# A change to a kernel

A Trainium2 kernel in raw Bass. Each change is traced through the code before it is run; then its result is given, and at the end why.

## The inputs

From the reference program:

~~~python
D_MODEL = 1024
BATCH = 1
SEQ = 256
DEPTH = 1
MEM_LEN = 256
BLOCK = 128
WINDOW = 128
EPS = 1e-6
DA_HEADS = 8
DA_HEAD_DIM = 64
DA_V_DIM = 2 * DA_HEAD_DIM
WA_HEADS = 16
WA_KV_HEADS = 4
WA_HEAD_DIM = 64
XA_HEADS = 4
XA_HEAD_DIM = 256
N_BRANCH = 3
DA_QK_W = DA_HEADS * 2 * DA_HEAD_DIM
DA_V_W = DA_HEADS * DA_V_DIM
WA_Q_W = WA_HEADS * WA_HEAD_DIM
WA_KV_W = WA_KV_HEADS * WA_HEAD_DIM
XA_W = XA_HEADS * XA_HEAD_DIM
GATE_W = N_BRANCH * D_MODEL
IN_WIDTHS = (DA_QK_W, DA_QK_W, DA_V_W, WA_Q_W, WA_KV_W, WA_KV_W, XA_W, GATE_W)
IN_W = sum(IN_WIDTHS)
N_EXPERTS = 16
EC_FACTOR = 2
D_EXPERT = 2048
LAMBDA_STD = 0.1
DEPTH_2 = 2
N_MIXERS = 2
HEAD_DIM = 64
N_HEADS = D_MODEL // HEAD_DIM
MIX_WIDTH = N_HEADS * HEAD_DIM
N_KV_A = max(1, N_HEADS // 8)
N_KV_B = max(1, N_HEADS // 4)
MOBA_BLOCK = 256
MOBA_TOPK = 3
MOBA_Q_CHUNK = 16
ROPE_THETA = 10000.0
NORM_EPS = 1e-5
NEG = -1e30
N_LAYERS_A = (DEPTH_2 + 1) // 2
N_LAYERS_B = DEPTH_2 // 2
DEPTH_3 = 2
D_FF = 2816
def setup_inputs(seed=0):
    out = dict(first_inputs(seed))
    for name, value in second_inputs(seed + 1).items():
        if name != "x":
            out[name + "_2"] = value
    for name, value in third_inputs(seed + 2).items():
        if name != "x":
            out[name + "_3"] = value
    return out
def setup_inputs(seed=0):
    import zlib
    import numpy as np
    out = dict(_drawn_inputs(seed))
    spreads = {}
    factors = {'mem_norm_g': 2.672, 'da_lambda_k2': 4.067}
    for name, (base, spread) in spreads.items():
        noise = np.random.default_rng([zlib.crc32(name.encode()), seed]).standard_normal(out[name].shape)
        drawn = base * np.exp(spread * noise) if base else spread * noise
        out[name] = __import__('jax').numpy.asarray(drawn.astype(out[name].dtype))
    for name, factor in factors.items():
        out[name] = (out[name] * factor).astype(out[name].dtype)
    return out
~~~

## The kernel

This version passes the check below. Parts that the changes do not touch are left out, as marked.

~~~python
from contextlib import ExitStack
import numpy as np
import concourse.bass as bass
from concourse import mybir
F32 = mybir.dt.float32
FR = mybir.dt.float32r
ALU = mybir.AluOpType
ACT = mybir.ActivationFunctionType
AX = mybir.AxisListType
P = 128
T = 256
D = 1024
STOP = 99
U = 1024
PARTS = (0, 12, 32, 41)
SLOT_UNIT = {0: 32, 1: 34, 2: 36, 3: 38, 4: 0, 5: 2, 6: 4, 7: 6, 8: 8, 9: 10, 10: 28, 11: 30}
NSLOT = len(SLOT_UNIT)
BIG = 2048
VEC = {}
for _n, _c in (("attn_norm_g", 8), ("mem_norm_g", 8), ("ffn_norm_g", 8), ("final_norm_g", 8), ("norm_g_2", 16),
               ("final_g_2", 8), ("ln_g_3", 48), ("ln_b_3", 48), ("rwkv_mu_3", 48), ("rwkv_w0_3", 8),
               ("rwkv_a0_3", 8), ("rwkv_k_k_3", 8), ("rwkv_k_a_3", 8), ("rwkv_r_k_3", 8), ("sgu_b_in_3", 32),
               ("da_subln_g", 1)):
    VEC[_n] = (sum(c for _, c in VEC.values()), _c)
NVEC = sum(c for _, c in VEC.values())
def const_tables():
# ... lines 27 to 48 left out
    out["iota32"] = np.tile(np.arange(32), (P, 1))
# ... lines 50 to 60 left out
    out["reset"] = np.tile((np.arange(T) % 64 != 0) * 1.0, (P, 1))
# ... lines 62 to 70 left out
CT = {n: a.shape[1] for n, a in const_tables().items()}
LATE = [n for n in CT if n in ("low", "upp", "uppi", "eye64", "reset", "sel", "selt") or n[:2] in ("ml", "mu")]
EARLY = [n for n in CT if n not in LATE]
COFF = {}
# ... lines 75 to 79 left out
NCONST = sum(CT[n] for n in EARLY)
class Queue:
    def __init__(self, sem):
        self.sem = sem
        self.n = 0
        self.ops = []
        self.seen = {}
    def wait(self, toks):
        for t in toks:
            if t is None:
                continue
            if isinstance(t, list):
                self.wait(t)
                continue
            key, sem, v = t
            if self.seen.get(key, 0) < v:
                self.seen[key] = v
                self.ops.append(lambda e, sem=sem, v=v: e.wait_ge(sem, v))
    def do(self, fn, *toks, inc=True):
        self.wait(toks)
        if not inc:
            self.ops.append(fn)
            return None
        self.n += 1
        self.ops.append(lambda e, fn=fn: fn(e).then_inc(self.sem, 1))
        return (id(self), self.sem, self.n)
    def now(self):
        return (id(self), self.sem, self.n) if self.n else None
    def play(self, e):
        for op in self.ops:
            op(e)
def MM(o, l, r, start, stop, skip=False):
    return lambda e: e.matmul(o, l, r, start=start, stop=stop, skip_group_check=skip)
def TR(o, i, ident):
    return lambda e: e.transpose(o, i, ident)
def TT(o, a, b, op):
    return lambda e: e.tensor_tensor(o, a, b, op)
def TS(o, a, s1, s2, op0, op1=None):
    if op1 is None:
        return lambda e: e.tensor_scalar(o, a, s1, None, op0)
    return lambda e: e.tensor_scalar(o, a, s1, s2, op0, op1)
def STT(o, a, s, b, op0, op1):
    return lambda e: e.scalar_tensor_tensor(out=o, in0=a, scalar=s, in1=b, op0=op0, op1=op1)
def CP(o, i):
    return lambda e: e.tensor_copy(o, i)
def RCP(o, i):
    return lambda e: e.reciprocal(o, i)
def RED(o, i, op, neg=False):
    if neg:
        return lambda e: e.tensor_reduce(o, i, AX.X, op, negate=True)
    return lambda e: e.tensor_reduce(o, i, AX.X, op)
def AC(o, i, f, **kw):
    return lambda e: e.activation(o, i, f, **kw)
def build(nc, A, out):
    with ExitStack() as ctx:
        def sb(name, cols):
            return ctx.enter_context(nc.sbuf_tensor(name, [P, cols], F32))
        def sem(name):
            return ctx.enter_context(nc.semaphore(name))
        af, ar = [], []
        for i in range(len(PARTS) - 1):
            n = (PARTS[i + 1] - PARTS[i]) * U
            with nc.sbuf_tensor("af%d" % i, [P, n], F32) as a:
                pass
            af.append(a)
            ar.append(ctx.enter_context(nc.sbuf_tensor("ar%d" % i, [P, n], FR)))
        mem = dict(af=af, ar=ar, cst=sb("cst", NCONST), vec=sb("vec", NVEC), xw=sb("xw", 3 * 1024),
                   ptw=sb("ptw", 1024), tw=sb("tw", 4 * 512), sm=sb("sm", 1024),
                   ps=ctx.enter_context(nc.psum_tensor("ps", [P, 8, 512], F32)))
        sems = {n: sem(n) for n in ("s_pe", "s_dve", "s_act", "s_pool", "s_sp", "s_small", "s_small2", "s_out", "s_side")}
# ... lines 150 to 153 left out
        PE, DV, AT, PO, SP = queues
        blk = ctx.enter_context(nc.Block())
        @blk.sync
        def _(e):
            SP.play(e)
            e.wait_ge(sems["s_out"], n_out)
        @blk.tensor
        def _(e):
            PE.play(e)
        @blk.scalar
        def _(e):
            AT.play(e)
        @blk.vector
        def _(e):
            DV.play(e)
        @blk.gpsimd
        def _(e):
            PO.play(e)
def emit(nc, A, out, mem, sems, ld_sem, plan, seen_loads):
    if True:
        af, ar, cst, vec, xw, ptw, tw, sm, ps = (mem[n] for n in ("af", "ar", "cst", "vec", "xw", "ptw", "tw", "sm", "ps"))
        PE, DV, AT, PO, SP = (Queue(sems[n]) for n in ("s_pe", "s_dve", "s_act", "s_pool", "s_sp"))
# ... lines 176 to 178 left out
        def C(name):
            return (xw if name in LATE else cst)[:, COFF[name]:COFF[name] + CT[name]]
        def V(name, i=0):
            o = VEC[name][0] + i
            return vec[:, o:o + 1]
        def Vs(name, i, n):
            o = VEC[name][0] + i
            return vec[:, o:o + n]
        def units_of(tensors, u, n):
            i = 0
            while u >= PARTS[i + 1]:
                i += 1
            assert u + n <= PARTS[i + 1]
            return tensors[i][:, (u - PARTS[i]) * U:(u + n - PARTS[i]) * U]
        def unit_f(u, n):
            return units_of(af, u, n)
        def unit_r(u, n):
            return units_of(ar, u, n)
        def B(i, n=1):
            return unit_f(12 + 2 * i, 2 * n)
        def R(i, n=1):
            return unit_r(12 + 2 * i, 2 * n)
        WH = [unit_r(0, 2), unit_r(4, 2)]
        WL = [unit_r(2, 2), unit_r(6, 2)]
        XP = (unit_r(8, 2), unit_r(10, 2))
        def f_(ap):
            return ap.bitcast(F32)
        def F(ap, n=8):
            return ap.rearrange("p (f t) -> p f t", f=n)
        IDN = C("ident")
        bank_rel = [[] for _ in range(8)]
        class Banks:
            def __init__(self, ids):
                self.ids, self.i = ids, 0
            def get(self):
                b = self.ids[self.i % len(self.ids)]
                self.i += 1
                w = bank_rel[b]
                bank_rel[b] = []
                return b, w
        def free_bank(b, *toks):
            bank_rel[b] = list(toks)
# ... lines 221 to 227 left out
        def fill(parts):
            s = slots[slot_i[0] % len(slots)]
            slot_i[0] += 1
            SP.wait(slot_rel[s])
            slot_rel[s] = []
            base = unit_f(SLOT_UNIT[s], 2)
            for view, src in parts:
                def go(e, dst=view(base), src=src, q=ld_sem[s]):
                    e.dma_start(dst, src).then_inc(q, 16)
                SP.ops.append(go)
                ld_n[s] += 16
            return s, base, ("ld%d" % s, ld_sem[s], ld_n[s])
        def load(*parts):
            seen_loads.append(None)
            rq[0] += 1
            return fill(parts)
        def free_slot(s, *toks):
            slot_rel[s] = list(toks)
# ... lines 246 to 259 left out
        def split_load(n, *parts):
            i = rq[0]
            rq[0] += 1
            seen_loads.append((n, parts))
            if i not in issued:
                issue(i, n, parts)
            if plan is not None and i + 1 < len(plan) and plan[i + 1] is not None:
                issue(i + 1, *plan[i + 1])
            j, ends = issued.pop(i)
            return (WH[j][:, 0:n], WL[j][:, 0:n]), ends, j
        def fence():
            seen_loads.append(None)
            rq[0] += 1
        def bar():
            return [q.now() for q in (PE, DV, AT, PO) if q.now()]
        def small(dst, src, g=0):
            def go(e, dst=dst, src=src, q=sems[("s_small", "s_small2")[g]]):
                e.dma_start(dst, src).then_inc(q, 16)
            AT.ops.append(go)
            ldc[g] += 16
# ... lines 280 to 282 left out
        CONST = ("const", sems["s_small"], ldc[0])
        SINK = sm[:, 0:32]
        LAM = sm[:, 32:288].rearrange("p (a b) -> p a b", a=4)
# ... lines 286 to 291 left out
        NSINK = sm[:, 288:320]
        LV = sm[:, 320:328]
        ST = sm[:, 384:512].rearrange("p (r c) -> p r c", r=4)
        RSTD = sm[:, 512:768]
        SM2 = sm[:, 768:1024]
        DB = Banks([0, 1])
        KB = Banks([0, 1, 2, 3, 4, 5, 6, 7])
        def fmsum(src, n, bank, w, *toks):
            for f in range(n):
                t = PE.do(MM(ps[:, bank, 0:T], C("ones"), src[:, f, :], f == 0, f == n - 1),
                          *(w + list(toks) if f == 0 else ()), inc=f == n - 1)
            return t
        def rstd_of(src, tmp, eps, banks, *toks):
            t = AT.do(AC(tmp, src, ACT.Square), *toks)
            b, w = banks.get()
            t = fmsum(F(tmp), 8, b, w, t)
            t = DV.do(TS(RSTD, ps[:, b, 0:T], eps, None, ALU.add), t, AT.now())
            free_bank(b, t)
            t = AT.do(AC(RSTD, RSTD, ACT.Sqrt), t)
            return DV.do(RCP(RSTD, RSTD), t)
        def split(src, pair, k, *toks):
            hi, lo = (F(v, v.shape[1] // T)[:, k, :] for v in pair)
            a = AT.do(AC(hi, src, ACT.Copy), *toks)
            return [a, DV.do(TT(lo, src, f_(hi), ALU.subtract), a)]
        def rms(src, tmp, dst, eps, g, banks, *toks, pair=None, pair_w=()):
            t = rstd_of(src, tmp, eps, banks, *toks)
            r = []
            for f in range(8):
                d = DV.do(STT(F(dst)[:, f, :], F(src)[:, f, :], g(f), RSTD, ALU.mult, ALU.mult), t, PE.now())
                r.append([d] if pair is None else split(F(dst)[:, f, :], pair, f, d, list(pair_w)))
            return r
# ... lines 323 to 341 left out
        def MM3(o, left, right, start, stop, *toks, inc=False, skip=False):
            (lh, ll), (rh, rl) = left, right
            PE.do(MM(o, lh, rh, start, False, skip), *toks, inc=False)
            PE.do(MM(o, lh, rl, False, False, skip), inc=False)
            return PE.do(MM(o, ll, rh, False, stop, skip), inc=inc)
        def both(pair, fn):
            return fn(pair[0]), fn(pair[1])
        def rdy(ready, k):
            return ready[k] if isinstance(ready, tuple) else ready
        def fm(x, wl, evac, ready, banks):
            wp, ends, jb = wl
            wp = both(wp, k_)
# ... lines 354 to 364 left out
        def run(g):
            last = None
            for last in g:
                pass
            return last
        def k_(ap, k=8):
            return ap.rearrange("p (k n) -> p k n", k=k)
        def wk(src, c0, n=256):
            return (lambda s: k_(s[:, 0:8 * n]), src.rearrange("(k p) n -> p k n", p=P)[:, :, c0:c0 + n])
        def proj_fm(x, src, c0, ncols, evac, ready, banks):
            for c in range(0, ncols, 256):
                yield from fm(x, split_load(2048, wk(src, c0 + c)), lambda bk, t, c=c: evac(c // 256, bk, t), ready, banks)
        def proj_tm(x, src, c0, ncols, evac, ready, banks):
            for c in range(0, ncols, 256):
                n = min(256, ncols - c)
                wp, ends, j = split_load(8 * n, wk(src, c0 + c, n))
                v = both(wp, k_)
                b, w = banks.get()
                for h in range(2):
                    for tt in range(2):
                        for k in range(4 * h, 4 * h + 4):
                            t = MM3(ps[:, b, tt * n:(tt + 1) * n], both(x, lambda u: u[:, k, tt * P:(tt + 1) * P]),
                                    both(v, lambda u: u[:, k, :]), k == 0 and tt == 0, k == 7, w, rdy(ready, k), ends[h],
                                    inc=(tt == 1 and k % 4 == 3), skip=True)
                    wfree[j][h] = [t]
                    if h == 1:
                        free_bank(b, *evac(c, ps[:, b, 0:2 * n].rearrange("p (t n) -> p t n", t=2), t))
                    yield t
        def proj_dup(x, src, c0, nkv, evac, ready, banks):
            sv = src.rearrange("(k p) n -> p k n", p=P)
            for j0 in range(0, nkv, 2):
                def at(s, jj, d):
                    return s.rearrange("p (k j d e) -> p k j d e", k=8, j=2, d=2)[:, :, jj, d, :]
                parts = []
                for jj in range(2):
                    c = c0 + 64 * (j0 + jj)
                    for d in range(2):
                        parts.append((lambda s, d=d, jj=jj: at(s, jj, d), sv[:, :, c:c + 64]))
                yield from fm(x, split_load(2048, *parts), lambda bk, t, j0=j0: evac(j0 // 2, bk, t), ready, banks)
        def acc_fm(x, nk, src, evac, ready, banks4):
            bk = [banks4.get() for _ in range(4)]
            sv = src.rearrange("(k p) n -> p k n", p=P)
            for k0 in range(0, nk, 2):
                wp, ends, j = split_load(2048, (lambda q: k_(q, 2), sv[:, k0:k0 + 2, :]))
                v = both(wp, lambda u: k_(u, 2))
                for kk in range(2):
                    k = k0 + kk
                    for f in range(8):
                        b, w = bk[f // 2]
                        i = f % 2
                        t = MM3(ps[:, b, i * T:(i + 1) * T], both(v, lambda u: u[:, kk, f * P:(f + 1) * P]),
                                both(x, lambda u: u[:, k, :]), k == 0 and i == 0, k == nk - 1,
                                rdy(ready, k), w, ends[kk], inc=f == 7 or (k == nk - 1 and i == 1), skip=True)
                        if k == nk - 1 and i == 1:
                            free_bank(b, *evac(f // 2, ps[:, b, :].rearrange("p (i t) -> p i t", t=T), t))
                    wfree[j][kk] = [t]
                    yield t
        def cp_act(dst, scale=None):
            def f(j, bk, t):
                n = bk.shape[1]
                kw = {} if scale is None else {"scale": scale}
                return [AT.do(AC(dst[:, 2 * j:2 * j + n, :], bk, ACT.Copy, **kw), t)]
            return f
        def cp_tm(dst):
            def f(c, bk, t):
                return [AT.do(AC(dst[:, :, c:c + bk.shape[2]], bk, ACT.Copy), t)]
            return f
        def to_tm(src, dst, banks, *toks):
            r = []
            first = True
            for tt in range(2):
                for h in range(2):
                    b, w = banks.get()
                    for i in range(4):
                        f = 4 * h + i
                        t = PE.do(TR(ps[:, b, i * P:(i + 1) * P], src[:, f, tt * P:(tt + 1) * P], IDN),
                                  *((w, *toks) if i == 0 else ()), inc=i == 3)
                    q = DV if h else AT
                    o = dst[:, tt, h * 512:(h + 1) * 512]
                    fn = CP(o, ps[:, b, :]) if h else AC(o, ps[:, b, :], ACT.Copy)
                    t = q.do(fn, t)
                    free_bank(b, t)
                    r.append(t)
            return r
        def to_fm(src, evac, banks, *toks):
# ... lines 450 to 460 left out
            return r
        S2 = Banks([2])
        PT2 = Banks([4])
        OB = Banks([6, 7])
        xfree = [[], [], []]
        ptfree = [[]]
        def attention(units, ready, done):
            state = []
            def stage_a(i, u):
                X = xw[:, (i % 3) * 1024:(i % 3 + 1) * 1024].rearrange("p (m c) -> p m c", m=2)
                st = ST[:, i % 4, :]
                b0, w0 = S2.get()
                w0 = w0 + bank_rel[b0 + 1]
                for qt in range(2):
                    for m in range(2):
                        t = u["scores"](m, qt, ps[:, b0 + m, qt * T:(qt + 1) * T], [w0, ready, u.get("ready")] if m + qt == 0 else [], qt == 1 and m == 1)
                S = ps[:, b0:b0 + 2, :]
                wx = xfree[i % 3]
                if u["bias"] is None:
                    tx = DV.do(CP(X, S), t, wx)
                elif len(u["bias"]) == 1:
# ... lines 482 to 484 left out
                    for m, (tab, fac) in enumerate(u["bias"]):
                        tx = DV.do(STT(X[:, m, :], tab, fac, S[:, m, :], ALU.mult, ALU.add), t, wx)
                free_bank(b0, tx)
                free_bank(b0 + 1, tx)
                X4 = X.rearrange("p m (q k) -> p (m q) k", q=2)
                nm, s, r = st[:, 0:4], st[:, 4:8], st[:, 8:12]
                t = DV.do(RED(nm, X4, ALU.max, neg=True), tx)
                sink = u["sink"]
                if sink is not None:
                    ns = NSINK[:, sink:sink + 2].unsqueeze(2).broadcast_to((P, 2, 2))
                    sk = SINK[:, sink:sink + 2].unsqueeze(2).broadcast_to((P, 2, 2))
                    n3 = nm.rearrange("p (m q) -> p m q", m=2)
                    t = DV.do(TT(n3, n3, ns, ALU.min), t)
                    e3 = st[:, 12:16].rearrange("p (m q) -> p m q", m=2)
                    te = DV.do(TT(e3, n3, sk, ALU.add), t)
                for g in range(4):
                    ta = AT.do(AC(X4[:, g, :], X4[:, g, :], ACT.Exp, bias=nm[:, g:g + 1], accum_out=s[:, g:g + 1]), t)
                if sink is not None:
                    ta = AT.do(AC(st[:, 12:16], st[:, 12:16], ACT.Exp), te)
                return X4, st, ta
            def stage_n(i, u, X4, st, ta):
                s, r = st[:, 4:8], st[:, 8:12]
                if u["sink"] is not None:
                    ta = DV.do(TT(s, s, st[:, 12:16], ALU.add), ta)
                t = DV.do(RCP(r, s), ta)
                if u["lam"] is not None:
                    t = DV.do(TS(r[:, 2:4], r[:, 2:4], u["lam"], None, ALU.mult), t)
                    maps = [0]
                    for qt in range(2):
                        t2 = DV.do(TS(X4[:, 2 + qt, :], X4[:, 2 + qt, :], r[:, 2 + qt:3 + qt], None, ALU.mult), t)
                        tn = DV.do(STT(X4[:, qt, :], X4[:, qt, :], r[:, qt:qt + 1], X4[:, 2 + qt, :], ALU.mult, ALU.add), t2)
                else:
                    maps = [0, 1]
                    for g in range(4):
                        tn = DV.do(TS(X4[:, g, :], X4[:, g, :], r[:, g:g + 1], None, ALU.mult), t)
                return i, X4, maps, tn
            def stage_b(u, i, X4, maps, tn):
                PT = ptw[:, :].rearrange("p (m k q) -> p m k q", m=2, k=2)
                tp = []
                for m in maps:
                    b = 4 + m
                    w = bank_rel[b]
                    for kt in range(2):
                        for qt in range(2):
                            t = PE.do(TR(ps[:, b, kt * T + qt * P:kt * T + (qt + 1) * P],
                                         X4[:, 2 * m + qt, kt * P:(kt + 1) * P], IDN),
                                      *((w, tn) if kt + qt == 0 else ()), inc=kt + qt == 2)
                    q = AT.do(AC(PT[:, m, :, :], ps[:, b, :].rearrange("p (k q) -> p k q", k=2), ACT.Copy), t, ptfree[0])
                    free_bank(b, q)
                    tp.append(q)
                xfree[i % 3] = [PE.now()]
                return u, PT, tp
            def stage_c(u, PT, tp):
                ptfree[0] = u["pv"](PT, tp)
                done.append(ptfree[0])
            prev = None
            for i, u in enumerate(units):
                if prev is not None:
                    n = stage_n(*prev)
                a = stage_a(i, u)
                yield
                if prev is not None:
                    c = stage_b(prev[1], *n)
                    yield
                    stage_c(*c)
                    yield
                prev = (i, u, *a)
            n = stage_n(*prev)
            yield
            c = stage_b(prev[1], *n)
            yield
            stage_c(*c)
            yield
        def par(a, b, ra=1, rb=1):
            live, at = {0: a, 1: b}, [0, 0]
            while live:
                i = min(live, key=lambda i: (at[i] + 1) / (ra, rb)[i])
                at[i] += 1
                try:
                    next(live[i])
                except StopIteration:
                    del live[i]
        def pv_pair(fns, ob=OB):
            v, dst = fns
            def go(PT, tp):
                b, w = ob.get()
                for kt in range(2):
                    for m in range(2):
                        t = PE.do(MM(ps[64 * m:64 * m + 64, b, 0:T], v(m, kt), PT[:, m, kt, :], kt == 0, kt == 1),
                                  *((w, tp) if m + kt == 0 else ()), inc=(m == 1 and kt == 1))
                d = AT.do(AC(dst, ps[:, b, 0:T], ACT.Copy), t)
                free_bank(b, d)
                return [t, d]
            return go
        def score_pair(q, k):
            def go(m, qt, o, w, inc):
                return PE.do(MM(o, q(m)[:, qt * P:(qt + 1) * P], k(m), True, True), *w, inc=inc)
            return go
        for q in (DV, PE, AT, PO):
            q.wait([CONST])
        x = B(0)
        H = both(XP, F)
        pr = lambda i, j: (R(i), R(j))
        t_h = tuple(rms(x, B(9), B(8), 1e-6, lambda f: V("attn_norm_g", f), KB, pair=XP))
        W1 = A["w_in"]
        daq, dak, dav, waq, wakv, xaq, mk = B(3), B(4), B(5), B(6), B(7), B(8), B(9)
# ... lines 591 to 593 left out
        WK = A["w_mem_kv"]
        mp = pr(4, 5)
        mp = pr(6, 7)
        def first():
            yield from proj_fm(H, W1, 0, 1024, cp_act(F(daq), 0.125), t_h, DB)
        tm2 = []
        def memory_norm():
# ... lines 601 to 612 left out
            yield
            tm2.extend(rms(B(2), B(9), B(8), 1e-6, lambda f: V("mem_norm_g", f), Banks([2, 3]), bar(), pair=mp))
            yield
        NLAM, SUBG = LV[:, 5:6], LV[:, 6:7]
        par(first(), memory_norm(), 2, 1)
        tmv = tm2
        run(proj_fm(H, W1, 1024, 1024, cp_act(F(dak)), t_h, KB))
        run(proj_tm(H, W1, 2048, 1024, cp_tm(xtm(dav)), t_h, KB))
        mvb = xaq
        odt = B(2)
        tda = bar()
        oda = []
        ODT = xtm(odt)
        def da_units():
            for h in range(8):
                def pv(PT, tp, h=h):
                    b, w = OB.get()
                    for qt in range(2):
                        for kt in range(2):
                            t = PE.do(MM(ps[:, b, qt * P:(qt + 1) * P], PT[:, 0, kt, qt * P:(qt + 1) * P],
                                         xtm(dav)[:, kt, h * P:(h + 1) * P], kt == 0, kt == 1),
                                      *((w, tp) if qt + kt == 0 else ()), inc=qt + kt == 2)
                    d = AT.do(AC(ODT[:, :, h * P:(h + 1) * P], ps[:, b, 0:T].rearrange("p (q e) -> p q e", q=2),
                                 ACT.Copy), t, tmv)
                    free_bank(b, d)
                    return [t, d]
# ... lines 639 to 642 left out
        def dense_a():
            yield from proj_fm(both(mp, F), WK, 0, 1024, cp_act(F(mk)), tm2, DB)
            yield from proj_tm(both(mp, F), WK, 1024, 1024, cp_tm(xtm(xaq)), tm2, DB)
            AT.wait([PE.now()])
            yield from proj_fm(H, W1, 3072, 1024, cp_act(F(waq), 0.125), t_h, DB)
            yield from proj_dup(H, W1, 4096, 4, cp_act(wak), t_h, DB)
            yield from proj_tm(H, W1, 4352, 256, cp_tm(wav), t_h, DB)
            yield from proj_fm(H, W1, 4608, 1024, cp_act(F(xq2), 0.0625), t_h, DB)
# ... lines 651 to 653 left out
        def wa_units():
            for j in range(8):
                kv = j // 2
                slopes = [float(np.exp2(np.float32(-8.0) * np.float32(h + 1) / np.float32(16))) for h in (2 * j, 2 * j + 1)]
                yield {"scores": score_pair(lambda m, j=j: F(waq)[64 * m:64 * m + 64, j, :],
                                            lambda m, kv=kv: wak[64 * m:64 * m + 64, kv, :]),
                       "bias": [(C("d2"), -slopes[0]), (C("d2"), -slopes[1])], "sink": 2 * j, "lam": None,
                       "pv": pv_pair((lambda m, kt, kv=kv: wav[:, kt, kv * 64:kv * 64 + 64], F(waq)[:, j, :]))}
        def da_norm():
            sq = B(4)
            o16 = odt.rearrange("p (a e) -> p a e", e=P)
            t = AT.do(AC(sq, odt, ACT.Square), twa)
            r16 = SM2[:, 0:16]
            t = DV.do(RED(r16, sq.rearrange("p (a e) -> p a e", e=P), ALU.add), t)
            t = DV.do(TS(r16, r16, 1.0 / 128, 1e-6, ALU.mult, ALU.add), t)
            t = AT.do(AC(r16, r16, ACT.Sqrt), t)
            t = DV.do(RCP(r16, r16), t)
            t = DV.do(TT(o16, o16, r16.unsqueeze(2).broadcast_to((P, 16, P)), ALU.mult), t)
            return t
        t = da_norm()
        op = pr(3, 4)
        def oda_split(j, bk, t):
            hi, lo = (F(v)[:, 2 * j:2 * j + 2, :] for v in op)
            a = AT.do(AC(hi, bk, ACT.Copy, scale=SUBG), t)
            return [a, DV.do(STT(lo, bk, SUBG, f_(hi), ALU.mult, ALU.subtract), a)]
# ... lines 679 to 681 left out
        def gate(n, dst):
            def ev(j, bk, t):
                return [AT.do(AC(F(dst)[:, 2 * j:2 * j + 2, :], bk, ACT.Sigmoid), t)]
            return proj_fm(H, W1, 5632 + n * 1024, 1024, ev, t_h, DB)
        def branch(o, wname, ready, G, add):
            def ev(j, bk, t):
                g, dst = (F(v)[:, 2 * j:2 * j + 2, :] for v in (G, merged))
                if not add:
                    return [DV.do(TT(dst, bk, g, ALU.mult), t, AT.now())]
                q = DV.do(TT(g, bk, g, ALU.mult), t, AT.now())
                PO.do(TT(dst, dst, g, ALU.add), q)
                return [q]
            return proj_fm(o, A[wname], 0, 1024, ev, ready, DB)
        def dense_b():
            yield from gate(0, B(2))
            yield from branch(both(op, F), "w_da_o", tod, B(2), False)
            AT.wait([DV.now()])
            yield from gate(1, B(2))
        owa = []
        par(attention(wa_units(), twa, owa), dense_b(), 26, 25)
# ... lines 702 to 704 left out
        def xa_units():
            for h in range(0, 4, 2):
                def scores(m, qt, o, w, inc, h=h):
                    for kk in range(2):
                        f = 2 * (h + m) + kk
                        t = PE.do(MM(o, F(xq2)[:, f, qt * P:(qt + 1) * P], F(mk)[:, f, :], kk == 0, kk == 1),
                                  *(w if kk == 0 else ()), inc=inc and kk == 1)
                    return t
                def pv(PT, tp, h=h):
                    r = []
                    for m in range(2):
                        b, w = OB.get()
                        for e in range(2):
                            for kt in range(2):
                                c = (h + m) * 256 + e * P
                                t = PE.do(MM(ps[:, b, e * T:(e + 1) * T], xtm(mvb)[:, kt, c:c + P], PT[:, m, kt, :],
                                             kt == 0, kt == 1), *((w, tp) if e + kt == 0 else ()), inc=e + kt == 2)
                        f = 2 * (h + m)
# ... lines 723 to 725 left out
                    return r
                yield {"scores": scores, "bias": None, "sink": None, "lam": None, "pv": pv}
        oxa = []
        def dense_c():
            yield from gate(2, B(7))
            yield from branch(both(wp2, F), "w_wa_o", tsp, B(2), True)
        par(attention(xa_units(), txa, oxa), dense_c(), 8, 17)
        txo = bar()
        xp2 = pr(6, 2)
        tsp = tuple(split(F(xq2)[:, f, :], xp2, f, txo) for f in range(8))
        run(branch(both(xp2, F), "w_xa_o", tsp, B(7), True))
        tmg = bar()
        mgp = pr(8, 9)
        tmg = tuple(split(F(merged)[:, f, :], mgp, f, tmg) for f in range(8))
        X = F(x)
        def resid(j, bk, t, scale=None):
            d = X[:, 2 * j:2 * j + 2, :]
            if scale is None:
                return [DV.do(TT(d, bk, d, ALU.add), t)]
            return [DV.do(STT(d, d, scale, bk, ALU.mult, ALU.add), t)]
        run(proj_fm(both(mgp, F), A["w_out"], 0, 1024, resid, tmg, KB))
        t1 = bar()
        def finish(src):
            SP.wait(bar())
            def go(e, src=src):
                e.dma_start(out, src).then_inc(out_sem, 16)
            SP.ops.append(go)
        def fin():
            return (PE, DV, AT, PO, SP), 16
# ... lines 755 to 758 left out
        def side(dst, src, *toks):
            PO.wait(toks)
            def go(e, dst=dst, src=src):
                e.dma_start(dst, src).then_inc(side_sem, 16)
            PO.ops.append(go)
            sd[0] += 16
            return ("side", side_sem, sd[0])
        fence()
        tx4 = bar()
        for i in range(4, 11):
            slots.append(i)
            free_slot(i, *tx4)
        h2 = B(1)
        th = rms(x, B(9), h2, 1e-6, lambda f: V("ffn_norm_g", f), KB, t1)
        H2T = xtm(B(2))
        s, base, tl = load((lambda q: q[:, 0:128].rearrange("p (k n) -> p k n", k=8),
                            A["w_router"].rearrange("(k p) n -> p k n", p=P)))
        wr = base[:, 0:128].rearrange("p (k n) -> p k n", k=8)
        b, w = KB.get()
        for tt in range(2):
            for k in range(8):
                t = PE.do(MM(ps[:, b, tt * 16:tt * 16 + 16], F(h2)[:, k, tt * P:(tt + 1) * P], wr[:, k, :], k == 0, k == 7),
                          *((w, th, tl) if k + tt == 0 else ()), inc=k == 7)
        free_slot(s, t)
        lg = SM2[:, 0:32].rearrange("p (t e) -> p t e", t=2)
        lmax = SM2[:, 32:34]
        lsum = SM2[:, 34:36]
        l2 = SM2[:, 36:68].rearrange("p (t e) -> p t e", t=2)
        pb = ps[:, b, 0:32].rearrange("p (t e) -> p t e", t=2)
        t = DV.do(RED(lmax, pb, ALU.max, neg=True), t)
        t = DV.do(TT(lg, pb, lmax.unsqueeze(2).broadcast_to((P, 2, 16)), ALU.add), t)
        free_bank(b, t)
        t = AT.do(AC(l2, lg, ACT.Exp), t)
        t = DV.do(RED(lsum, l2, ALU.add), t)
        t = DV.do(RCP(lsum, lsum), t)
        t = DV.do(TT(lg, l2, lsum.unsqueeze(2).broadcast_to((P, 2, 16)), ALU.mult), t)
        taff = t
        b, w = KB.get()
        for tt in range(2):
            t = PE.do(TR(ps[0:16, b, tt * P:(tt + 1) * P], lg[:, tt, :], IDN), *((w, t) if tt == 0 else ()), inc=tt == 1)
# ... lines 799 to 811 left out
        t = DV.do(TS(pos, pos, -1.0, None, ALU.add), t)
        b, w = KB.get()
        for tt in range(2):
            t = PE.do(TR(ps[:, b, tt * 16:tt * 16 + 16], pos[:, tt * P:(tt + 1) * P], IDN[0:16, 0:16]),
                      *((w, t) if tt == 0 else ()), inc=tt == 1)
        posT = l2.rearrange("p t e -> p (t e)")
        t = DV.do(CP(posT, ps[:, b, 0:32]), t)
        free_bank(b, t)
        OH = B(5)[:, 0:1024]
        GW = B(5)[:, 1024:2048]
        a32 = lambda v: v.rearrange("p (a j) -> p a j", j=32)
        t = DV.do(TT(a32(OH), posT.unsqueeze(2).broadcast_to((P, 32, 32)),
                     C("iota32").unsqueeze(1).broadcast_to((P, 32, 32)), ALU.is_equal), t)
        toh = t
        t = DV.do(TT(a32(GW), a32(OH), lg.rearrange("p t e -> p (t e)").unsqueeze(2).broadcast_to((P, 32, 32)), ALU.mult), t)
        tgw = t
        tt_ = to_tm(F(h2), H2T, KB, th)
        XE = B(3, 2).rearrange("p (d c) -> p d c", d=8)
        txe = []
        for d in range(8):
            b, w = KB.get()
            for tt in range(2):
                t = PE.do(MM(ps[:, b, :], H2T[:, tt, d * P:(d + 1) * P], OH[:, tt * 512:(tt + 1) * 512], tt == 0, tt == 1),
                          *((w, tt_, toh) if tt == 0 else ()), inc=tt == 1)
            t = AT.do(AC(XE[:, d, :], ps[:, b, :], ACT.Copy), t) if d % 2 else DV.do(CP(XE[:, d, :], ps[:, b, :]), t)
            free_bank(b, t)
            txe.append(t)
        GT = B(7)[:, 0:1024].rearrange("p (g t) -> p g t", g=4)
        for g2 in range(2):
            b, w = KB.get()
            for i in range(2):
                for tt in range(2):
# ... lines 844 to 849 left out
        YE = B(7)[:, 1024:2048]
        AT_ = B(6).rearrange("p (f c) -> p f c", f=16)
        EB, TB, YB = Banks([0, 1, 2, 3]), Banks([4, 5]), Banks([6, 7])
# ... lines 853 to 855 left out
        for g in range(4):
            for q in range(4):
                ba, wa_ = EB.get()
                bu, wu = EB.get()
                for k in range(8):
                    for n, bb in (("w_exp_gate", ba), ("w_exp_up", bu)):
                        s, base, tl = load((lambda s: k_(s, 4),
                                            A[n][4 * g:4 * g + 4, k * P:(k + 1) * P, q * 512:(q + 1) * 512].rearrange("e p n -> p e n")))
                        for e in range(4):
                            c = (4 * g + e) * 32
                            t = PE.do(MM(ps[32 * e:32 * e + 32, bb, :], XE[:, k, c:c + 32], k_(base, 4)[:, e, :], k == 0, k == 7),
                                      tl, txe, wa_, wu, inc=e == 3)
                        free_slot(s, t)
# ... lines 869 to 882 left out
            for k in range(16):
                for c in range(2):
                    s, base, tl = load((lambda s: k_(s, 4),
                                        A["w_exp_down"][4 * g:4 * g + 4, k * P:(k + 1) * P, c * 512:(c + 1) * 512].rearrange("e p n -> p e n")))
                    for e in range(4):
                        t = PE.do(MM(ps[32 * e:32 * e + 32, by[c][0], :], AT_[:, k, 32 * e:32 * e + 32],
                                     k_(base, 4)[:, e, :], k == 0, k == 15),
                                  tl, tat, by[0][1], by[1][1], inc=e == 3)
# ... lines 891 to 895 left out
            for j in range(4):
                b, w = TB.get()
                for i in range(2):
                    d = 2 * j + i
                    t = PE.do(MM(ps[:, b, i * T:(i + 1) * T], YE[:, d * P:(d + 1) * P], GT[:, g, :], True, True),
                              *((w, ty) if i == 0 else ()), inc=i == 1)
                free_bank(b, *resid(j, ps[:, b, :].rearrange("p (i t) -> p i t", t=T), t))
# ... lines 903 to 907 left out
        if STOP == 2:
            finish(x)
            return fin()
        xb = B(1)
        tx = rms(x, B(9), xb, 1e-6, lambda f: V("final_norm_g", f), KB, bar())
        x = xb
        X = F(x)
        for l in range(2):
            src, nkv = (A["w_in_a_2"], 2) if l == 0 else (A["w_in_b_2"], 4)
            tn = tuple(rms(x, B(9), B(2), 1e-5, lambda f, l=l: V("norm_g_2", 8 * l + f), KB, tx, bar(), pair=XP, pair_w=bar()))
            HN = H
            qb, kvb, zb = B(3), B(5), B(6)
            kd = F(kvb[:, 0:128 * 2 * nkv], nkv)
            vt = kvb[:, 1024:1024 + 2 * 64 * nkv].rearrange("p (t n) -> p t n", t=2)
            RB = Banks([4, 5])
            def rope(dst, j, ready):
                d = dst[:, 2 * j:2 * j + 2, :]
                b, w = RB.get()
                t = PE.do(MM(ps[:, b, :], C("rot"), d, True, True), w, AT.now())
                tmp = tw[:, (j % 2) * 512:(j % 2 + 1) * 512].rearrange("p (i t) -> p i t", t=T)
                cs = C("cos").unsqueeze(1).broadcast_to((P, 2, T))
                sn = C("sin").unsqueeze(1).broadcast_to((P, 2, T))
                ta = DV.do(TT(tmp, ps[:, b, :].rearrange("p (i t) -> p i t", t=T), sn, ALU.mult), t)
                free_bank(b, ta)
                t = DV.do(TT(d, d, cs, ALU.mult), t)
                ready.append(DV.do(TT(d, d, tmp, ALU.add), t, ta))
            kr, qr = [], []
            def dense_q(j0, j1):
                for j in range(j0, j1):
                    yield from proj_fm(HN, src, 256 * j, 256, lambda _, bk, t, j=j: cp_act(F(qb), 0.125)(j, bk, t), tn, DB)
                    if j >= 1:
                        rope(F(qb), j - 1, qr)
                        yield
            run(proj_dup(HN, src, 1024, nkv, cp_act(kd), tn, DB))
            run(proj_tm(HN, src, 1024 + 64 * nkv, 64 * nkv, cp_tm(vt), tn, DB))
            for j in range(nkv // 2):
                rope(kd, j, kr)
            run(dense_q(0, 2))
            trope = [kr, bar()]
            def units():
                for j in range(8):
                    kv_ = 2 * j // (16 // nkv)
                    yield {"ready": qr[j // 2], "scores": score_pair(lambda m, j=j: F(qb)[64 * m:64 * m + 64, j, :],
                                                lambda m, kv_=kv_: kd[64 * m:64 * m + 64, kv_, :]),
                           "bias": [(C("ma") if l == 0 else C("mb"), 1.0)], "sink": 16 + 2 * j if l == 0 else None,
                           "lam": None,
                           "pv": pv_pair((lambda m, kt, kv_=kv_: vt[:, kt, kv_ * 64:kv_ * 64 + 64], F(qb)[:, j, :]))}
            def silu_z(j, bk, t):
                return [AT.do(AC(F(zb)[:, 2 * j:2 * j + 2, :], bk, ACT.Silu), t)]
            def dense_z():
                yield from dense_q(2, 4)
                rope(F(qb), 3, qr)
                yield
                yield from proj_fm(HN, src, 1024 + 128 * nkv, 1024, silu_z, tn, DB)
            par(attention(units(), trope, []), dense_z(), 26, 16)
            tb = bar()
            tz = []
            zp = pr(7, 8)
            for f in range(8):
                q_ = F(qb)[:, f, :]
                t = DV.do(TT(q_, q_, F(zb)[:, f, :], ALU.mult), tb)
                tz.append(split(q_, zp, f, t))
            run(proj_fm(both(zp, F), A["w_out_2"][l], 0, 1024, resid, tuple(tz), KB))
            tx = bar()
            if STOP == 3 and l == 0:
                finish(x)
                return fin()
        x3 = B(0)
        tx = rms(x, B(9), x3, 1e-5, lambda f: V("final_g_2", f), KB, tx, pair=XP, pair_w=bar())
        x = x3
        X = F(x)
# ... lines 979 to 982 left out
        TMP, Y = B(1), B(2)
        FB, QB = Banks([0, 1, 2, 3]), Banks([4, 5, 6, 7])
        ALPHA = float((2 * 2) ** 0.25)
        def ynew(scale):
            def f(j, bk, t):
                return [DV.do(STT(F(Y)[:, 2 * j:2 * j + 2, :], X[:, 2 * j:2 * j + 2, :], scale, bk, ALU.mult, ALU.add), t)]
            return f
        def norm3(l, i, eps):
            return ln(Y, TMP, x, eps, lambda f: V("ln_g_3", (3 * l + i) * 8 + f), lambda f: V("ln_b_3", (3 * l + i) * 8 + f),
                      FB, bar(), pair=XP)
        def ffn(l, idx, ready):
            ready = tuple(ready)
            src = A["ffn_w_in_3"][l, idx]
            ap_ = (unit_r(18, 6)[:, 0:22 * T], unit_r(24, 6)[:, 0:22 * T])
# ... lines 997 to 1000 left out
            for c in range(11):
                G = tw[:, (c % 4) * 512:(c % 4 + 1) * 512].rearrange("p (i t) -> p i t", t=T)
                tk = []
                def ev0(bk, t):
                    tk.append(AT.do(AC(G, bk, ACT.Silu), t, tfree[c % 4]))
                    return tk
                def ev1(bk, t):
                    d = DV.do(TT(G, G, bk, ALU.mult), t, tk)
                    hi, lo = (v[:, 2 * c:2 * c + 2, :] for v in act)
                    a = AT.do(AC(hi, G, ACT.Copy), d, tst)
                    tfree[c % 4] = [a, DV.do(TT(lo, G, f_(hi), ALU.subtract), a)]
                    ta.extend([tfree[c % 4]] * 2)
                    return [d]
                for i, ev in enumerate((ev0, ev1)):
                    run(fm(H, split_load(2048, wk(src, i * 2816 + c * 256)), ev, ready, FB))
            run(acc_fm(act, 22, A["ffn_w_out_3"][l, idx], ynew(2 * ALPHA), tuple(ta), QB))
        def sgu(ready):
            ready = tuple(ready)
            tb = bar()
            VB, UB = B(5, 2), B(3, 2)
# ... lines 1021 to 1024 left out
            def ev_v(c, bk, t):
                d = Vt[:, :, c:c + 256]
                t = DV.do(TT(d, bk, B(7)[:, c:c + 256].unsqueeze(1).broadcast_to((P, 2, 256)), ALU.add), t, ts_)
                AT.do(AC(d, d, ACT.Gelu), t)
                return [t]
            def ev_u(j, bk, t):
                for i in range(2):
                    r = AT.do(AC(U_[:, 2 * j + i, :], bk[:, i, :], ACT.Gelu, bias=V("sgu_b_in_3", 2 * j + i)), t)
                return [r]
            run(proj_tm(H, A["sgu_w_in_3"], 2048, 2048, ev_v, ready, FB))
            tv = bar()
            stt = SM2[:, 0:48].rearrange("p (t c s) -> p t c s", t=2, c=4)
# ... lines 1037 to 1098 left out
        def rwkv():
            t0 = bar()
            S0, S1, S2_, S3 = (unit_f(u, 2) for u in (0, 2, 4, 6))
            DT = cst[:, P:P + BIG]
            XX = B(1)
            R_, K_, SG, A_, G_, VV = B(3), B(4), B(5), B(6), B(7), B(8)
# ... lines 1105 to 1108 left out
            xm_free = [list(t0), list(t0)]
            def mixed(m, two=True):
                i = nxm[0] % 2
                nxm[0] += 1
                d = (B(2), B(9))[i]
                r = []
                pe = PE.now()
                for f in range(8):
                    t = DV.do(STT(F(d)[:, f, :], F(XX)[:, f, :], V("rwkv_mu_3", 8 * m + f), X[:, f, :], ALU.mult, ALU.add),
                              txx, xm_free[i])
                    r.append(split(F(d)[:, f, :], XP, f, t, pe) if two else t)
                xm_free[i] = list(r[-1]) if two else []
                return (i, F(d), t) if not two else tuple(r)
            def lora(xm, t, wv, tl, n, func, dst):
                b, w = FB.get()
                for k in range(8):
                    t = PE.do(MM(ps[0:n, b, 0:T], wv[:, k, :], xm[:, k, :], k == 0, k == 7),
                              *((w, t, tl) if k == 0 else ()), inc=k == 7)
                q = AT.do(AC(dst, ps[0:n, b, 0:T], func), t)
                free_bank(b, q)
                return t, q
# ... lines 1130 to 1143 left out
            def second(parts, j):
                b, w = FB.get()
                for i in range(2):
                    f = 2 * j + i
                    for n, (wv, z, t) in enumerate(parts):
                        t = PE.do(MM(ps[:, b, i * T:(i + 1) * T], wv[:, f * P:(f + 1) * P], z, n == 0, n == len(parts) - 1),
                                  w, t, tl2, tl4, inc=n == len(parts) - 1)
                return b, t
# ... lines 1152 to 1173 left out
            KK, BV = B(2), B(9)
# ... lines 1175 to 1207 left out
            BON = RSTD[:, 0:32]
# ... lines 1209 to 1221 left out
            PC = RSTD[:, 32:64].rearrange("p (f c) -> p f c", f=8)
# ... lines 1223 to 1226 left out
            def v4(m):
                return m.rearrange("p (t h i s) -> p t h i s", t=2, h=2, i=8)
# ... lines 1229 to 1252 left out
            T_, G, XS = B(2), B(4), B(9)
            bc = lambda n: C(n).unsqueeze(1).broadcast_to((P, 32, 64))
            m3 = lambda v: v.rearrange("p (a s) -> p a s", s=64)
            NM = tw
# ... lines 1257 to 1275 left out
            def at4(m):
                return lambda tt, h, i: v4(m)[:, tt, h, i, :]
            def vat(m):
                return lambda tt, h, i: m[:, tt, (2 * i + h) * 64:(2 * i + h) * 64 + 64]
            def of(*lists):
                return lambda tt, h: [v[2 * tt + h] for v in lists]
# ... lines 1282 to 1288 left out
                def add_to(m, *toks):
                    def f(tt, h, bk, t):
                        o = v4(m)[:, tt, h, :, :]
                        return DV.do(TT(o, o, bk, ALU.add), t, *toks)
                    return f
# ... lines 1294 to 1319 left out
            ST_ = ptw[:, 0:512].rearrange("p (i v) -> p i v", i=8)
            SX = ptw[:, 512:1024].rearrange("p (i v) -> p i v", i=8)
            Us = B(1)[:, 0:1024].rearrange("p (h i v) -> p h i v", h=2, i=8)
            ts = DV.do(lambda e: e.memset(ptw[:, 0:512], 0.0))
            SQ, YN, VB = Z, B(4), B(6)
# ... lines 1325 to 1401 left out
            def gated(j, bk, t):
                t = DV.do(TT(F(R_)[:, 2 * j:2 * j + 2, :], bk, F(G_)[:, 2 * j:2 * j + 2, :], ALU.mult), t)
                q = split(F(R_)[:, 2 * j:2 * j + 2, :], XP, slice(2 * j, 2 * j + 2), t)
                r.extend([q, q])
                return [t]
# ... lines 1407 to 1419 left out
_VEC_SRC = list(VEC)
def kernel(**inputs):
    import concourse.bacc as _bacc
    from concourse.bass_utils import run_bass_kernel_spmd as _run
    I = {n: np.asarray(a) for n, a in inputs.items()}
    nc = _bacc.Bacc("TRN2", target_bir_lowering=False, num_devices=1)
    arrays, A = {}, {}
    def give(name, a):
        a = np.ascontiguousarray(a)
        arrays["in_" + name] = a
        A[name] = nc.dram_tensor("in_" + name, a.shape, mybir.dt.from_np(a.dtype), kind="ExternalInput").ap()
    def fmaj(a):
        return a.reshape(T, 8, P).transpose(2, 1, 0).reshape(P, 8 * T)
# ... lines 1433 to 1451 left out
    o = nc.dram_tensor("out_0_dram", (P, 8 * T), F32, kind="ExternalOutput").ap()
# ... lines 1453 to 1457 left out
~~~

## The check

Each version is built for the chip and then run in the instruction-level simulator with its race detector on. The run must end, and the outputs must be finite and agree with the reference within bounds. A version can fail by a data race, a semaphore race, a deadlock, NaN or inf, wrong values, a read of memory that it has not written, or a refusal by the build. The simulator fills memory that was never written with NaN and refuses most reads of bytes that still belong to an earlier tile.

## Change 1, to the kernel above

~~~diff
--- before.py
+++ after.py
@@ -497,9 +497,12 @@
                     t = DV.do(TT(n3, n3, ns, ALU.min), t)
                     e3 = st[:, 12:16].rearrange("p (m q) -> p m q", m=2)
                     te = DV.do(TT(e3, n3, sk, ALU.add), t)
+                return X4, st, t, te if sink is not None else None
+            def stage_e(u, X4, st, t, te):
+                nm, s = st[:, 0:4], st[:, 4:8]
                 for g in range(4):
                     ta = AT.do(AC(X4[:, g, :], X4[:, g, :], ACT.Exp, bias=nm[:, g:g + 1], accum_out=s[:, g:g + 1]), t)
-                if sink is not None:
+                if u["sink"] is not None:
                     ta = AT.do(AC(st[:, 12:16], st[:, 12:16], ACT.Exp), te)
                 return X4, st, ta
             def stage_n(i, u, X4, st, ta):
@@ -545,7 +548,9 @@
                 yield
                 if prev is not None:
                     c = stage_b(prev[1], *n)
-                    yield
+                a = stage_e(u, *a)
+                yield
+                if prev is not None:
                     stage_c(*c)
                     yield
                 prev = (i, u, *a)
@@ -780,6 +785,9 @@
                 t = PE.do(MM(ps[:, b, tt * 16:tt * 16 + 16], F(h2)[:, k, tt * P:(tt + 1) * P], wr[:, k, :], k == 0, k == 7),
                           *((w, th, tl) if k + tt == 0 else ()), inc=k == 7)
         free_slot(s, t)
+        trt = t
+        tt_ = to_tm(F(h2), H2T, Banks([4, 5, 6, 7]), th)
+        t = trt
         lg = SM2[:, 0:32].rearrange("p (t e) -> p t e", t=2)
         lmax = SM2[:, 32:34]
         lsum = SM2[:, 34:36]
@@ -825,7 +833,6 @@
         toh = t
         t = DV.do(TT(a32(GW), a32(OH), lg.rearrange("p t e -> p (t e)").unsqueeze(2).broadcast_to((P, 32, 32)), ALU.mult), t)
         tgw = t
-        tt_ = to_tm(F(h2), H2T, KB, th)
         XE = B(3, 2).rearrange("p (d c) -> p d c", d=8)
         txe = []
         for d in range(8):
@@ -920,10 +927,10 @@
             kd = F(kvb[:, 0:128 * 2 * nkv], nkv)
             vt = kvb[:, 1024:1024 + 2 * 64 * nkv].rearrange("p (t n) -> p t n", t=2)
             RB = Banks([4, 5])
-            def rope(dst, j, ready):
+            def rope(dst, j, ready, *toks):
                 d = dst[:, 2 * j:2 * j + 2, :]
                 b, w = RB.get()
-                t = PE.do(MM(ps[:, b, :], C("rot"), d, True, True), w, AT.now())
+                t = PE.do(MM(ps[:, b, :], C("rot"), d, True, True), w, *toks)
                 tmp = tw[:, (j % 2) * 512:(j % 2 + 1) * 512].rearrange("p (i t) -> p i t", t=T)
                 cs = C("cos").unsqueeze(1).broadcast_to((P, 2, T))
                 sn = C("sin").unsqueeze(1).broadcast_to((P, 2, T))
@@ -931,17 +938,20 @@
                 free_bank(b, ta)
                 t = DV.do(TT(d, d, cs, ALU.mult), t)
                 ready.append(DV.do(TT(d, d, tmp, ALU.add), t, ta))
-            kr, qr = [], []
+            kr, qr, qtok = [], [], []
             def dense_q(j0, j1):
                 for j in range(j0, j1):
-                    yield from proj_fm(HN, src, 256 * j, 256, lambda _, bk, t, j=j: cp_act(F(qb), 0.125)(j, bk, t), tn, DB)
+                    def ev(_, bk, t, j=j):
+                        qtok.append(cp_act(F(qb), 0.125)(j, bk, t))
+                        return qtok[j]
+                    yield from proj_fm(HN, src, 256 * j, 256, ev, tn, DB)
                     if j >= 1:
-                        rope(F(qb), j - 1, qr)
+                        rope(F(qb), j - 1, qr, qtok[j - 1])
                         yield
             run(proj_dup(HN, src, 1024, nkv, cp_act(kd), tn, DB))
             run(proj_tm(HN, src, 1024 + 64 * nkv, 64 * nkv, cp_tm(vt), tn, DB))
             for j in range(nkv // 2):
-                rope(kd, j, kr)
+                rope(kd, j, kr, AT.now())
             run(dense_q(0, 2))
             trope = [kr, bar()]
             def units():
@@ -956,7 +966,7 @@
                 return [AT.do(AC(F(zb)[:, 2 * j:2 * j + 2, :], bk, ACT.Silu), t)]
             def dense_z():
                 yield from dense_q(2, 4)
-                rope(F(qb), 3, qr)
+                rope(F(qb), 3, qr, qtok[3])
                 yield
                 yield from proj_fm(HN, src, 1024 + 128 * nkv, 1024, silu_z, tn, DB)
             par(attention(units(), trope, []), dense_z(), 26, 16)
~~~

### Trace

1. The hunks in order:
   - Hunk 1 splits `stage_a`. The four Exp activations and the sink Exp move to a new `stage_e` (buffers X in `xw`, `st` in `sm`).
   - Hunk 2 calls `stage_e` after `stage_b` and makes the second yield unconditional.
   - Hunk 3 issues `to_tm(F(h2), H2T, ...)` right after the router matmuls, on `Banks([4, 5, 6, 7])`, and saves `t` in `trt`.
   - Hunk 4 removes the old `to_tm` on `KB`.
   - Hunks 5 to 7 give `rope` explicit tokens in place of an inner `AT.now()`, through a list `qtok`.

2. Values passed by `stage_a` and `stage_e`. `return X4, st, t, te if sink is not None else None` is a four-tuple, and `stage_e(u, X4, st, t, te)` takes it after `u`. `te` is named only where a sink defined it. With a sink, `t` is the DV min into `n3`, which is `nm`; without one it is the `RED`. So the Exp bias is the final value. `stage_e` returns `X4, st, ta`, and `prev = (i, u, *a)` feeds `stage_n(i, u, X4, st, ta)`. The shapes agree.

3. Do the later Exps still precede their readers and clear the next writers?
   - For i=0: stage_a(0), yield, stage_e(0), yield.
   - For i=1: `stage_n(*prev)` on DV waits `ta`(0), then stage_a(1), stage_b(0), stage_e(1), stage_c(0).
   - X uses `i % 3`. stage_a(3) rewrites X[0] and waits `xfree[0]`, set by stage_b(0), whose transposes waited `tn`, which follows Exp 0.
   - `st` uses `i % 4`. stage_a(4) on DV follows stage_n(0) on DV, which had waited Exp 0. With a sink, that `ta` is the last ACT op, so `nm` and `st[:, 12:16]` are read by then.

   The `ta` wait in `stage_n` and `xfree` close this.

4. Can the new ACT order form a cycle? In trip i, ACT carries the PT copies of unit i-1 and then Exp(i). The copies wait for PE transposes, which wait for `tn`, which waits for Exp(i-1), earlier on ACT. Every token in `Queue.do` belongs to an instruction emitted already, so each wait points back in emission order. No cycle results.

5. The yield count. Attention over 8 units gave 1+21+3 = 25 yields and now gives 26. This moves attention later by one step relative to the dense generator. In the layers, `qr[j // 2]` must exist when unit j is drawn.
   - `dense_q(0, 2)` leaves one entry.
   - The weight 16 fits two yields per `fm`: 6·2+3 = 15, plus the stop.
   - `rope` for pairs 1, 2 and 3 then falls in dense steps 3, 6 and 7, at 0.1875, 0.375 and 0.4375.
   - Units 2, 4 and 6 are drawn in attention steps 6, 12 and 18, at 0.231, 0.462 and 0.692.

   Each entry exists first. The body of `fm` is partly left out, but the shift only widens the margin.

6. Dense code interleaved with attention. Does the shift break a dependence such as `AT.wait([PE.now()])` in `dense_a` or `AT.wait([DV.now()])` in `dense_b`? Those guard dense buffers: `waq` = B(6) after the reads of `mp`, and B(2) after the DV branch. The dense emission order is unchanged, and attention issues no loads, so the plan of `split_load` is the same.

7. The router bank. `b, w = KB.get()` leaves `bank_rel[b] = []`, and `pb` in that bank is read by DV only after the new `to_tm` is emitted. Is `b` among 4 to 7? If it were, the transposes would overwrite the logits with no wait. Gets on `KB` so far:
   - first rms 1;
   - `dak` 4;
   - `dav` 4, making 9;
   - `w_out` 4;
   - ffn rms 1, making 14.

   That count alone would select bank 6.

8. Step 7 lacks one call. `op = pr(3, 4)` with `oda_split` is filled by `to_fm`, whose call falls in lines left out. `oda_split(j, bk, t)` covers 2 of 8 blocks per call, hence four gets. If that call uses `KB`, as the other work outside `par` does, the count is 18 and the router takes index 18 mod 8 = 2. Bank 2 is outside 4 to 7. If it used another bank list, bank 6 would be hit. `memory_norm`, partly left out, shows its own `Banks([2, 3])`. The printed lines leave this open but favour bank 2.

9. The other sides of `to_tm`.
   - `H2T` is B(2), last read as `xp2` by PE and as a gate by PO. `t1 = bar()` follows both, the rms waits `t1`, the transposes wait `th`, and the copies wait the transposes.
   - B(2) is units 16 and 17, which no slot in `SLOT_UNIT` covers.
   - `t = trt` restores the router token for `RED(lmax, pb, ...)`, and `b` is not altered by the callee.
   - `tt_` is still defined before `XE`.
   - Lines 799 to 811 are left out; their scratch cannot be seen.

   Later `KB` gets move by four. Each carries the tokens of `bank_rel`, and each bank visible there is freed after its read.

10. `rope` with narrower tokens. The rot matmul reads `d` = pair j-1 of `qb`, written by one ACT copy in `cp_act`. `qtok[j]` holds that copy, one append per j, since `bk` has two blocks and covers the pair. `dense_q(0, 2)` fills entries 0 and 1, and `dense_q(2, 4)` fills 2 and 3. The list is new per layer. `rope(F(qb), j - 1, qr, qtok[j - 1])` and `qtok[3]` index existing entries.

11. What else did `AT.now()` protect? Banks 4 and 5 are shared with `stage_b`, whose ACT copy out of them is recorded by `free_bank(b, q)`, so `RB.get()` returns it in `w`. The Trainium skill's PSUM page makes two engines on one bank and quadrant at once an error, so this wait is needed, and it is present. DV's in-place multiply of `d` follows `ta`, which waited the matmul. For `kd`, `AT.now()` is evaluated at the call and gives the same token. The scores wait `qr`.

12. Forecast: no printed line yields a fault. The riskiest new access is the transposes into banks 4 to 7 while the logits are pending. It is closed by the router's `KB.get()` landing on bank 2, with the hidden `to_fm` call counted. The version is expected to pass.

Verdict before the run: it passes the check (chance of passing: 84 in 100).

### Result

The version failed with a data race.

~~~text
PsumBankConflict: PSUM bank conflict (core 0): DVE READ(ps) and the earlier Activation READ(ps) both use PSUM bank 6, partitions 0-31, and nothing orders them: the earlier instruction is Activation instruction #354 and engine DVE is only synchronized with Activation instructions through #352.
Prior Instruction I-20933 : ACT Activation wait:S[s_pe]>=196 out=[dt.float32@af1_set+5120:[[20480, 128], [1, 512]]] in=[dt.float32@ps_set+3072:[[4096, 128], [1, 512]], 0, 1, 0] func=ActivationFunctionType.Copy  update:S[s_act]++1
Current Instruction I-23637 : DVE TensorReduce out=[dt.float32@sm_set+800:[[1024, 128], [1, 2]]] in=[dt.float32@ps_set+3072:[[4096, 128], [16, 2], [1, 16]]] op=AluOpType.max axis=AxisListType.X negate=True  update:S[s_dve]++1
~~~

## Trying a fix

The message pairs Activation copy #354, reading bank 6 at `ps_set+3072`, with the DVE `RED(lmax, pb, ALU.max, neg=True)`, which reads the router logits there; DVE had waited only through #352. Step 7's count was right and step 8's guess of bank 2 wrong: the router takes index 14 of `KB`, bank 6. Its get cleared `bank_rel[6]`, and no release exists until the logits are read. Hunk 3's `Banks([4, 5, 6, 7])` starts its own rotation, so its third get also returns 6, with no token. The transposes overwrite the logits before that ACT copy. An extra wait on the RED could not restore them. The repair must keep `to_tm` early but off the open bank; one shared rotation, `KB`, supplies 7, 0, 1, 2.

~~~diff
--- before.py
+++ after.py
@@ -787,5 +787,5 @@
         free_slot(s, t)
         trt = t
-        tt_ = to_tm(F(h2), H2T, Banks([4, 5, 6, 7]), th)
+        tt_ = to_tm(F(h2), H2T, KB, th)
         t = trt
         lg = SM2[:, 0:32].rearrange("p (t e) -> p t e", t=2)
~~~

After router bank 6, `to_tm` takes banks 7, 0, 1 and 2 with their release tokens, so logits and transposes never share a bank. The two following transposes likely take 3 and 4, and the total of `KB` gets before `XE` is unchanged. Remaining risks are scratch in the left-out lines 799 to 811 overlapping `H2T`, and a later fault in the attention or `rope` hunks. Their printed waits hold, so a pass is likely. Chance of passing: 87 in 100.

The patched version passed the check.

The pass confirms that `KB` keeps `to_tm` off the live router bank and that no further fault shows in this check; the patched version was not run on a chip. The patch cures the fault and keeps the early issue, giving up only the separate bank list. That the two following transposes take banks 3 and 4 rests partly on the left-out lines 799 to 811. The attention and `rope` hunks were not tested alone.

## Why change 1 failed

The rule comes from `Banks.get`, which empties `bank_rel[b]`: until `free_bank(b, t)` after the logits' last read, another taker of `b` waits for nothing. Formerly `to_tm` came after that call, so a get of this bank carried its token.

A chip is harmed: the logits are wrong by the code, and the Trainium skill's PSUM page makes an ACT read against a DVE read in one bank and quadrant at the same time an error.

The trace in hindsight. Step 8 went wrong. Step 7 had the right count, 1+4+4+4+1 = 14 gets, and named the exact overwrite. Step 8 then added four gets for a `to_fm` call whose bank list is not printed, because that call "as the other work outside `par` does" would use `KB`. That guess at an unseen line displaced what the printed lines gave. Its premise is also false in the printed code: `run(branch(both(xp2, F), "w_xa_o", tsp, B(7), True))` stands outside `par`, and `branch` takes its banks from `DB`.

Step 9 checked that `b` as a name "is not altered by the callee" and that `t = trt` restores the token, but not that the bank's contents survive. Nothing in the fixed list `Banks([4, 5, 6, 7])` excludes the live `b`.

Step 12 rests on step 8 and falls with it. The yield counts in step 5 recount correctly: 25 before, 26 after.

To carry over. When a use of PSUM banks is moved ahead of the reads of a bank already taken, check that none of its gets returns that bank before the bank's `free_bank`: here `get` clears the bank's release list, so a second taker waits for nothing until then. A list may hold the bank, as `KB` does, if its rotation does not reach it in that time.
